# A change to a kernel

A Trainium2 kernel in raw Bass. Each change is traced through the code before it is run; then its result is given, and at the end why.

## The inputs

From the reference program:

~~~python
D_MODEL = 1024
BATCH = 1
SEQ = 256
DEPTH = 2
DEC_BATCH = 8
DEC_SEQ = 8
PAST_LEN = 1024
PAGE_SIZE = 128
N_A_LAYERS = DEPTH // 2
N_B_LAYERS = DEPTH - N_A_LAYERS
H_A = 8
DK_A = D_MODEL // (2 * H_A)
DV_A = D_MODEL // H_A
QK_W = H_A * DK_A
V_W = H_A * DV_A
IN_A_W = 2 * QK_W + 2 * V_W + 2 * H_A
CHUNK = 64
H_B = 8
HD_B = D_MODEL // H_B
QB_W = H_B * HD_B
BLOCK = 256
TOPK = 3
Q_BLOCK = 64
D_FF = 4 * D_MODEL
ALPHA = (2.0 * DEPTH) ** 0.25
BETA = (8.0 * DEPTH) ** -0.25
LN_EPS = 1e-5
F32 = jnp.float32
kernel_name = "yoco_mlstm_moba_decoder_step"
_drawn_inputs = setup_inputs
def setup_inputs(seed: int = 0) -> dict:
    key = jax.random.key(seed)
    ks = jax.random.split(key, 20)
    nrm = jax.random.normal
    n_pages = PAST_LEN // PAGE_SIZE
    n_used = DEC_BATCH * n_pages
    n_pool = (5 * n_used + 3) // 4
    page_table = jax.random.permutation(ks[0], n_pool)[:n_used].reshape(DEC_BATCH, n_pages).astype(jnp.int32)
    x_prompt = nrm(ks[1], (BATCH, SEQ, D_MODEL), F32)
    x_sample = nrm(ks[2], (DEC_BATCH, DEC_SEQ, D_MODEL), F32)
    state_C = 0.5 * nrm(ks[3], (N_A_LAYERS, DEC_BATCH, H_A, DK_A, DV_A), F32)
    state_n = nrm(ks[4], (N_A_LAYERS, DEC_BATCH, H_A, DK_A), F32)
    state_m = nrm(ks[5], (N_A_LAYERS, DEC_BATCH, H_A), F32)
    cache_k = nrm(ks[6], (n_pool, PAGE_SIZE, H_B, HD_B), F32)
    cache_v = nrm(ks[7], (n_pool, PAGE_SIZE, H_B, HD_B), F32)
    in_scale = jnp.concatenate([jnp.ones((2 * QK_W,), F32), jnp.full((V_W,), BETA, F32),
                                jnp.ones((V_W + 2 * H_A,), F32)]) * (D_MODEL ** -0.5)
    w_in_a = nrm(ks[8], (N_A_LAYERS, D_MODEL, IN_A_W), F32) * in_scale
    b_gate_a = jnp.concatenate([0.1 * nrm(ks[9], (N_A_LAYERS, H_A), F32),
                                3.0 + jax.random.uniform(ks[10], (N_A_LAYERS, H_A), F32, 0.0, 3.0)], axis=-1)
    w_out_a = nrm(ks[11], (N_A_LAYERS, V_W, D_MODEL), F32) * (V_W ** -0.5 * BETA)
    w_q_b = nrm(ks[12], (N_B_LAYERS, D_MODEL, QB_W), F32) * (D_MODEL ** -0.5)
    w_out_b = nrm(ks[13], (N_B_LAYERS, QB_W, D_MODEL), F32) * (QB_W ** -0.5 * BETA)
    kv_scale = jnp.concatenate([jnp.ones((QB_W,), F32), jnp.full((QB_W,), BETA, F32)]) * (D_MODEL ** -0.5)
    w_kv = nrm(ks[14], (D_MODEL, 2 * QB_W), F32) * kv_scale
    w_up = nrm(ks[15], (DEPTH, D_MODEL, D_FF), F32) * (D_MODEL ** -0.5)
    w_down = nrm(ks[16], (DEPTH, D_FF, D_MODEL), F32) * (D_FF ** -0.5 * BETA)
    ln_g = 1.0 + 0.02 * nrm(ks[17], (DEPTH, 2, D_MODEL), F32)
    ln_b = 0.02 * nrm(ks[18], (DEPTH, 2, D_MODEL), F32)
    return {"x_prompt": x_prompt, "x_sample": x_sample, "state_C": state_C, "state_n": state_n,
            "state_m": state_m, "cache_k": cache_k, "cache_v": cache_v, "page_table": page_table,
            "w_in_a": w_in_a, "b_gate_a": b_gate_a, "w_out_a": w_out_a, "w_q_b": w_q_b,
            "w_out_b": w_out_b, "w_kv": w_kv, "w_up": w_up, "w_down": w_down,
            "ln_g": ln_g, "ln_b": ln_b}
def setup_inputs(seed=0):
    import zlib
    import numpy as np
    out = dict(_drawn_inputs(seed))
    spreads = {}
    factors = {}
    for name, (base, spread) in spreads.items():
        noise = np.random.default_rng([zlib.crc32(name.encode()), seed]).standard_normal(out[name].shape)
        drawn = base * np.exp(spread * noise) if base else spread * noise
        out[name] = jnp.asarray(drawn.astype(out[name].dtype))
    for name, factor in factors.items():
        out[name] = (out[name] * factor).astype(out[name].dtype)
    return out
~~~

## The kernel

This version passes the check below. Parts that the changes do not touch are left out, as marked.

~~~python
import numpy as np
import concourse.bass as bass
from concourse import mybir
from contextlib import ExitStack
F32 = mybir.dt.float32
F32R = mybir.dt.float32r
I32 = mybir.dt.int32
ALU = mybir.AluOpType
ACT = mybir.ActivationFunctionType
AX = mybir.AxisListType
DM = 1024
NC8 = DM // 128
TP, TS = 256, 64
T = TP + TS
RING = 12
NB, LS = 8, 8
# ... lines 17 to 30 left out
RAW, SPL = 4, 4
# ... lines 32 to 87 left out
    before = sum(1 for x in range(q) if (x in ACT_QUADS) == mine)
    return (0 if mine else 1), 8 * before + t % 8 + 1
def build(nc, x_prompt, x_sample, state_C, state_n, state_m, cache_k, cache_v, page_table,
          w_in_a, b_gate_a, w_out_a, w_q_b, w_out_b, w_kv, w_up, w_down, ln_g, ln_b,
          c_base, c_mlstm, c_sel, c_attn,
          y_prompt, y_sample, p_C, p_n, p_m, p_k, p_v, s_C, s_n, s_m, s_k_d, s_v_d):
    ctx = ExitStack()
    with ctx:
# ... lines 96 to 106 left out
        WL = [put(f"w_lo{i}", [128, 8, 128], F32R) for i in range(SPL)]
        X = put("x", [128, NC8, T])
        xh_at = at[0]
        XH = put("x_hi", [128, NC8, T], F32R)
        XL = put("x_lo", [128, NC8, T], F32R)
# ... lines 112 to 127 left out
        lnT = put("ln_cols", [128, 64])
# ... lines 129 to 139 left out
        C0 = put("C", [128, 4, NB, 128], F32, a)
# ... lines 141 to 146 left out
        WGL = put("wg_lo", [128, 8, 128], F32R, ewk)
# ... lines 148 to 185 left out
        rs = put("ln_rstd", [128, T], F32, ln_at)
# ... lines 187 to 193 left out
        ON = []
# ... lines 195 to 204 left out
        PO = put("own_probs", [128, 2, 2, 64], F32, b_)
# ... lines 206 to 208 left out
        ps = [ctx.enter_context(nc.psum_tensor(f"ps{i}", [128, 512], F32)) for i in range(8)]
# ... lines 210 to 217 left out
        s_xt, s_xh, s_xl, s_xf = sem("x_turned"), sem("x_hi_done"), sem("x_lo_done"), sem("x_copied")
# ... lines 219 to 229 left out
        s_kt, s_wk, s_km, s_cp, s_cadd, s_np, s_nadd = [
# ... lines 231 to 236 left out
        s_st, s_lnp, s_var, s_rs, s_t, s_F, s_al2 = [
# ... lines 238 to 253 left out
        s_co, s_po = sem("c_stored"), sem("prompt_state_stored")
        SCORE_BANK = (4, 7, 5, 6)
        TURN_BANK = (2, 3, 0, 2)
# ... lines 257 to 275 left out
        def _(sp):
# ... lines 277 to 299 left out
            for j in range(4):
                for h2 in range(2):
                    sp.dma_start(C0[64 * h2:64 * h2 + 64, j, :, :],
                                 state_C[0, :, 2 * j + h2].rearrange("b k v -> k b v")).then_inc(s_c0, 16)
# ... lines 304 to 315 left out
            sp.wait_ge(s_co, 16 * 8)
# ... lines 317 to 325 left out
            def pages(first, last):
                g = first
                while g < last:
                    cache, off = (cache_k, 0) if g < NPG else (cache_v, NPG)
                    end = min(last, NPG if g < NPG else 2 * NPG)
# ... lines 331 to 344 left out
            for u in range(4 * Q_WQ, 4 * Q_WOB + 2):
                load_unit(u, wsrc(u))
            sp.wait_ge(s_lo, 8 * Q_WOB)
            pages(4, 8)
            sp.wait_ge(s_mm, 8 * Q_WQ + 8)
            pages(8, 2 * NPG)
            for u in range(4 * Q_WOB + 2, 4 * Q_WOB + 4):
                sp.wait_ge(s_used, 2 * NPG)
                load_unit(u, wsrc(u))
            mlp_loads(Q_MLP1, 1)
        @block.tensor
        def _(pe):
            mm = nc.tensor.matmul
            def dense(t, hi, lo, chunk_ready=None, turn=0, ev_shift=0):
                if t >= 2 and not (t % 8 == 3 and t // 8 in SIDE_BY_SIDE):
                    e, n = evac(t - 2)
                    pe.wait_ge(s_ev[e], n + ev_shift)
                pe.wait_ge(s_lo, t + 1 + 16 * turn)
                out = dense_bank(t)[:, 0:T]
                for k in range(8):
                    if chunk_ready is not None:
                        pe.wait_ge(*chunk_ready(k))
                    mm(out, WH[t % SPL][:, k, :], hi[:, k, :], start=(k == 0), stop=False)
                    mm(out, WH[t % SPL][:, k, :], lo[:, k, :], start=False, stop=False)
                    last = mm(out, WL[t % SPL][:, k, :], hi[:, k, :], start=False, stop=(k == 7))
                last.then_inc(s_mm, 1)
            def dense3(t0, hi, lo, chunks, turn=0, ev_shift=0):
                for i in range(2):
# ... lines 373 to 380 stand in the diff
                            pe.wait_ge(s_lo, t + 1 + 16 * turn)
                        out = dense_bank(t)[:, 0:T]
                        mm(out, WH[t % SPL][:, k, :], hi[:, k, :], start=(k == 0), stop=False)
                        mm(out, WH[t % SPL][:, k, :], lo[:, k, :], start=False, stop=False)
                        last = mm(out, WL[t % SPL][:, k, :], hi[:, k, :], start=False, stop=(k == 7))
                        if k == 7:
                            last.then_inc(s_mm, 1)
            def turn3(bank, src):
                nc.tensor.transpose(bank[:, 0:128], src[:, 0:128], ident)
                nc.tensor.transpose(bank[:, 128:256], src[:, 128:256], ident)
                return nc.tensor.transpose(bank[0:64, 256:384], src[:, 256:320], ident)
            pe.wait_ge(s_base, 16)
            pe.wait_ge(s_x, 32)
            for n in range(8):
                if n >= 2:
                    pe.wait_ge(s_xf, n - 1)
                c = slice(128 * n, 128 * n + 128)
                bank = ps[2 + n % 2]
                nc.tensor.transpose(bank[:, 0:128], VT[:, 0, c], ident)
                nc.tensor.transpose(bank[:, 128:256], VT[:, 1, c], ident)
                nc.tensor.transpose(bank[:, 256:320], VT[0:64, 2, c], ident[0:64, 0:64]).then_inc(s_xt, 1)
            pe.wait_ge(s_ln, 32)
            nc.tensor.transpose(ps[4][:, 0:64], lnN[:, :], ident[0:64, 0:64]).then_inc(s_lnt, 1)
            pe.wait_ge(s_gl, 1)
            for k in range(8):
                pe.wait_ge(s_xl, k + 1)
                mm(ps[5][:, 0:T], WGH[:, k, :], XH[:, k, :], start=(k == 0), stop=False)
                mm(ps[5][:, 0:T], WGH[:, k, :], XL[:, k, :], start=False, stop=False)
                last = mm(ps[5][:, 0:T], WGL[:, k, :], XH[:, k, :], start=False, stop=(k == 7))
            last.then_inc(s_gp, 1)
            for n in range(8):
                dense(8 * Q_QK + n, XH, XL)
            pe.wait_ge(s_n0, 16)
            for j in range(4):
                last = nc.tensor.transpose(ps[7][:, 352 + 8 * j:360 + 8 * j], n0[:, 128 * j:128 * j + 128],
# ... lines 416 to 423 left out
            for j in range(4):
                s = sel[:, (8 + j) * 128:(9 + j) * 128]
                mm(ps[7][:, 64 + 64 * j:128 + 64 * j], s, atr[:, :], start=True, stop=True)
                last = mm(ps[7][:, 320 + 8 * j:328 + 8 * j], s, ael, start=True, stop=True)
            last.then_inc(s_colp, 1)
            def state_times_q():
                pe.wait_ge(s_c0, 16 * 8)
                pe.wait_ge(s_aqz, 1)
                for j in range(4):
                    for bb in range(4):
                        for h2 in range(2):
                            for half in range(2):
                                b, row = 4 * half + bb, 64 * h2 + 32 * half
                                last = mm(ps[2 + 4 * h2][row:row + 32, 128 * j:128 * j + 128],
                                          aqZ[64 * h2:64 * h2 + 64, j, b, :], C0[64 * h2:64 * h2 + 64, j, b, :],
                                          start=(j == 0 and bb == 0), stop=True, skip_group_check=True)
                last.then_inc(s_cq, 1)
            for n in range(8):
                if n == 6:
                    state_times_q()
                dense(8 * Q_V + n, XH, XL)
# ... lines 445 to 454 left out
            for h in range(H):
# ... lines 456 to 467 left out
                dense(8 * Q_O + h, XH, XL)
# ... lines 469 to 490 left out
            def state_step(n):
# ... lines 492 to 508 left out
                if 3 <= n < 7:
# ... lines 510 to 513 left out
                    for half in range(2):
                        if j >= 2:
                            pe.wait_ge(s_cadd, 2 * j - 3 + half)
                        rows = slice(32 * half, 32 * half + 32)
                        for c in range(4):
                            h, k0 = 2 * j + c // 2, 128 * j + 32 * c
                            last = mm(c_bank(j, half)[32 * c:32 * c + 32, :], wsK[rows, 2, k0:k0 + 32],
                                      Vm[rows, h, :, :].rearrange("p b v -> p (b v)"), start=True, stop=True,
                                      skip_group_check=True)
                        last.then_inc(s_cp, 1)
# ... lines 524 to 526 left out
            def ln_stats(l):
# ... lines 528 to 534 left out
                mm(ps[2][:, 0:T], ones, X[:, 7, :], start=False, stop=True).then_inc(s_lnp, 1)
                pe.wait_ge(s_sq7, l + 1)
                mm(ps[3][:, 0:T], ones, FS[0][:, :], start=False, stop=True).then_inc(s_lnp, 1)
            def mlp(q0, xl0, hl0):
# ... lines 539 to 542 left out
                dense3(up0, XH, XL, xl0)
                for n in range(3, 8):
                    dense(up0 + n, XH, XL)
                down(0)
                with pe.Fori(1, 4) as g:
                    for n in range(8):
                        dense(up0 + n, XH, XL, None, g, 8 * g)
# ... lines 550 to 564 left out
            dense3(8 * Q_WK, XH, XL, 16)
            kv_turn(0)
            kv_turn(1)
            for n in range(3, 8):
                dense(8 * Q_WK + n, XH, XL)
                kv_turn(n - 1)
            for n in range(8):
                dense(8 * Q_WV + n, XH, XL)
# ... lines 573 to 603 left out
            for n in range(8):
                dense(8 * Q_WQ + n, XH, XL)
# ... lines 606 to 609 left out
            def turn_page(P):
# ... lines 611 to 617 left out
                for h in range(H):
                    last = nc.tensor.transpose(ps[page_banks(P)[h // 4]][:, 128 * (h % 4):128 * (h % 4) + 128],
                                               page[P % RING][:, 128 * h:128 * h + 128], ident)
                last.then_inc(s_used, 1)
            def own_scores():
                pe.wait_ge(s_tv, 8)
                for G in range(2):
                    for a_ in range(2):
                        for j in range(4):
                            h, c = 4 * a_ + j, 128 * G + 64 * a_
                            last = mm(ps[7][32 * j:32 * j + 32, c:c + 64],
                                      QA[:, h, TP + 32 * G:TP + 32 * G + 32], KA[:, h, TP:T], start=True, stop=True,
                                      skip_group_check=True)
                last.then_inc(s_own, 1)
            def score_pair(pair):
                G, bb, r = pair // 16, pair // 4 % 4, pair % 4
                pe.wait_ge(s_kA, 2 * pair + 2)
                pe.wait_ge(s_kD, 2 * pair + 2)
                if pair % 16 == 0:
                    pe.wait_ge(s_qz, G + 1)
                if pair == 2:
                    pe.wait_ge(s_ownr, 1)
                    pe.wait_ge(s_pA, H)
                if pair in (16, 18):
                    pe.wait_ge(s_Lr, 2 + pair - 16)
                for a_ in range(2):
                    for j in range(4):
                        last = mm(ps[SCORE_BANK[2 * a_ + r // 2]][32 * j:32 * j + 32,
                                                                  256 * (r % 2):256 * (r % 2) + 256],
                                  QZ[G][:, 4 * a_ + j, bb, :], KT[pair % 2][:, 4 * a_ + j, :],
                                  start=(bb == 0 and r % 2 == 0), stop=True, skip_group_check=True)
                last.then_inc(s_sc, 1)
            def probs_turn(G):
# ... lines 651 to 653 left out
                for a_ in range(2):
                    last = nc.tensor.transpose(ps[1][0:64, 128 * a_:128 * a_ + 128], PO[:, G, a_, :], ident)
                last.then_inc(s_ptt, 1)
                for c in range(4):
                    for i in range(4):
# ... lines 659 to 662 left out
                        last = nc.tensor.transpose(ps[TURN_BANK[c]][:, 128 * i:128 * i + 128],
                                                   L[G][:, m // 8, 128 * (m % 8):128 * (m % 8) + 128], ident)
                    last.then_inc(s_ptt, 1)
# ... lines 666 to 678 left out
            def page_values(G, bb):
                for p in range(PAGES):
                    g = NPG + 32 * G + 8 * bb + p
                    pe.wait_ge(s_in[g % RING], 16 * (g // RING + 1))
                    for a_ in range(2):
                        for j in range(4):
                            h, c = 4 * a_ + j, 256 * (bb % 2) + 128 * a_
                            last = mm(o_bank(G, bb)[32 * j:32 * j + 32, c:c + 128],
# ... lines 687 to 689 left out
                    last.then_inc(s_used, 1)
            def out_turn(G):
                pe.wait_ge(s_on, G + 1)
                for bb in range(4):
                    for a_ in range(2):
                        c = 256 * (bb % 2) + 128 * a_
                        last = nc.tensor.transpose(o_bank(G, bb)[:, c:c + 128], ON[G][:, bb, a_, :], ident)
                last.then_inc(s_ot, 1)
            p_step(7)
            own_scores()
            turn_page(0)
            turn_page(1)
            p_step(8)
            turn_page(2)
            turn_page(3)
            score_pair(0)
            p_step(9)
            for pair in range(2, NPG // 2):
                turn_page(2 * pair)
                turn_page(2 * pair + 1)
                score_pair(pair - 1)
            score_pair(NPG // 2 - 1)
            for G in range(2):
                probs_turn(G)
                own_values(G)
                for bb in range(4):
                    page_values(G, bb)
                    if G == 1 and bb == 0:
                        out_turn(0)
            out_turn(1)
            for n in range(8):
                dense(8 * Q_WOB + n, XH, XL, (lambda k: (s_xl, 24 + k + 1)) if n == 0 else None)
            ln_stats(2)
# ... lines 723 to 729 stand in the diff
                turn3(ps[4 + n % 2], X[:, n, :]).then_inc(s_tp, 1)
        @block.scalar
        def _(act):
            A = nc.scalar.activation
            own = Own(act, s_a)
            def split(t, turn=0):
                u = t // 2
                if t % 2 == 0:
                    act.wait_ge(s_raw[u % RAW], 16 * (u // RAW + 1) + 32 * turn)
                if t >= SPL:
                    act.wait_ge(s_mm, t - SPL + 1 + 16 * turn)
                A(WH[t % SPL][:, :, :], raw[u % RAW][:, :, 128 * (t % 2):128 * (t % 2) + 128], ACT.Copy)\
                    .then_inc(s_hi, 1)
            def tile(t, turn=0):
                act.wait_ge(s_mm, t + 1 + 16 * turn)
                return dense_bank(t)[:, 0:T]
            act.wait_ge(s_gw, 16)
            act.wait_ge(s_gz, 1)
            A(WGH[:, :, 0:8], wgraw[:, :, 0:8], ACT.Copy)
            A(WGH[:, :, 32:40], wgraw[:, :, 8:16], ACT.Copy).then_inc(s_gh, 1)
# ... lines 750 to 757 stand in the diff
                A(R[2][:, :], R[2][:, :], ACT.Ln, bias=1.0).then_inc(s_gln, 1)
            def rows_exp():
                act.wait_ge(s_mt, 1)
                A(R[1][:, :], R[1][:, :], ACT.Exp, scale=-1.0).then_inc(s_emn, 1)
                act.wait_ge(s_wsl, 1)
                A(R[5][:, :], R[5][:, :], ACT.Exp).then_inc(s_ws, 1)
                act.wait_ge(s_al, 2)
                A(atr[:, :], atr[:, :], ACT.Exp).then_inc(s_aex, 1)
                A(ael, ael, ACT.Exp).then_inc(s_aex, 1)
            for n in range(8):
                t = 8 * Q_QK + n
                if n == 0:
                    rows_log()
                if n == 2:
                    rows_exp()
                if n < 4:
                    A(qT[:, n, :], tile(t), ACT.Copy).then_inc(s_ev[0], 1)
                else:
                    A(kT[:, n - 4, :], tile(t), ACT.Copy, scale=DK ** -0.5).then_inc(s_ev[0], 1)
                split(t + 4)
            for n in range(8):
                t = 8 * Q_V + n
                if n == 7:
                    act.wait_ge(s_cq, 1)
                    A(CQ[0:64, :, :], ps[2][0:64, :].rearrange("p (j v) -> p j v", j=4), ACT.Copy).then_inc(s_cqc, 1)
                    A(CQ[64:128, :, :], ps[6][64:128, :].rearrange("p (j v) -> p j v", j=4), ACT.Copy)\
                        .then_inc(s_cqc, 1)
# ... lines 785 to 787 left out
                A(FR[n % 2][:, :], o, ACT.Copy).then_inc(s_ev[0], 1)
                split(t + 4)
            def h_rounded(h):
                act.wait_ge(s_hg, h + 1)
                A(HH[:, h, :], hg[:, :], ACT.Copy).then_inc(s_hh, 1)
# ... lines 793 to 797 left out
            for h in range(H):
# ... lines 799 to 810 left out
                A(eo[h % 2][:, :], o, ACT.Exp, scale=-1.0).then_inc(s_ev[0], 1)
                act.wait_ge(s_emp, h + 1)
                if h >= 1:
                    act.wait_ge(s_pd, h)
                A(emS[:, :], ps[4][:, 0:T], ACT.Copy).then_inc(s_emc, 1)
                if h >= 1:
                    h_rounded(h - 1)
                split(t + 4)
            abs_den(H - 1)
            h_rounded(H - 1)
            outs = [0]
            def store(dst, src):
                act.dma_start(dst, src, allow_slow_non_contiguous=True).then_inc(s_out, 16)
                outs[0] += 1
            for n in range(8):
                t = 8 * Q_WOA + n
                split(t + 4)
                if n == 3:
                    act.wait_ge(s_np, 1)
                    A(npr[:, :], ps[4][0:1, :], ACT.Copy)
                    A(Wst[:, :], ps[3][:, :], ACT.Copy).then_inc(s_nadd, 1)
                    act.wait_ge(s_nadd, 2)
                    for h2 in range(2):
                        act.dma_start(p_C[0, 0].rearrange("(j t) k v -> t k j v", t=2)[h2],
                                      Wst[64 * h2:64 * h2 + 64, :].rearrange("p (j v) -> p j v", j=4)).then_inc(s_po, 16)
                    act.dma_start(p_n[0, 0].rearrange("h k -> (h k)").unsqueeze(0), npr[:, :]).then_inc(s_po, 16)
                    act.dma_start(s_n[0].rearrange("b h k -> b (h k)"), nout[:, :]).then_inc(s_po, 16)
                if n == 2:
# ... lines 839 to 849 stand in the diff
                A(FS[0][:, :], X[:, 7, :], ACT.Square).then_inc(s_sq7, 1)
# ... lines 851 to 859 stand in the diff
                        ins.then_inc(s_F, 1)
                    else:
                        own(ins)
                        A(XH[:, n - 1:n + 1, :], X[:, n - 1:n + 1, :], ACT.Copy).then_inc(s_xh, 2)
            def mlp(q0):
                with act.Fori(0, 4) as g:
                    mlp_round(8 * q0, q0, g, 8)
            def mlp_last(q0):
                with act.Fori(0, 3) as g:
                    mlp_round(8 * q0, q0, g, 8)
                mlp_round(8 * q0, q0, 3, 4)
            def mlp_round(up0, q0, g, splits):
                sq0 = 8 * UPS.index(q0)
                for n in range(8):
                    t = up0 + n
                    o = tile(t, g)
                    if n >= 2:
                        act.wait_ge(s_sq, (sq0 + n - 1) + 8 * g)
                    A(FR[n % 2][:, :], o, ACT.Relu).then_inc(s_ev[0], 1)
                    split(t + 4, g)
                    act.wait_ge(s_sq, sq0 + n + 1 + 8 * g)
                    A(HH[:, n, :], FS[n % 2][:, :], ACT.Copy).then_inc(s_hh, 1)
# ... lines 882 to 887 stand in the diff
            act.wait_ge(s_out, 16 * outs[0])
            def kv_out(i):
                act.wait_ge(s_tp, i + 1)
                if i >= 2:
                    act.wait_ge(s_to[i % 2], 32 * (i // 2))
                A(KO[i % 2][:, 0:2, :], ps[4 + i % 2][:, 0:256].rearrange("p (t c) -> p t c", t=2), ACT.Copy)
                A(KO[i % 2][0:64, 2, :], ps[4 + i % 2][0:64, 256:384], ACT.Copy).then_inc(s_tc, 1)
                act.wait_ge(s_tc, i + 1)
                act.dma_start(p_k[0, :, i, :].rearrange("(t p) d -> p t d", p=128), KO[i % 2][:, 0:2, :])\
                    .then_inc(s_to[i % 2], 16)
                act.dma_start(s_k_rows[:, i, :], KO[i % 2][0:64, 2, :]).then_inc(s_to[i % 2], 16)
            s_k_rows = s_k_d.rearrange("b t h d -> (b t) h d")
            for n in range(8):
                t = 8 * Q_WK + n
                A(KA[:, n, :], tile(t), ACT.Copy).then_inc(s_ev[0], 1)
                split(t + 4)
                if n >= 1:
                    kv_out(n - 1)
            for n in range(8):
                t = 8 * Q_WV + n
                o = tile(t)
                if n >= 2:
                    act.wait_ge(s_tp, 8 + n - 1)
                A(FR[n % 2][:, :], o, ACT.Copy).then_inc(s_ev[0], 1)
                split(t + 4)
                if n == 0:
                    kv_out(7)
            def p_exp(h):
# ... lines 916 to 919 left out
            def p_copy(h):
# ... lines 921 to 923 left out
                A(PTt[h % 2][:, :], ps[3][:, 0:384], ACT.Copy).then_inc(s_pTc, 1)
            def p_step(i):
                if 0 <= i - 2 < H:
                    act.wait_ge(s_pV, i - 2 + 1)
                    A(AT[:, i - 2, :], ps[6][:, 0:256], ACT.Copy).then_inc(s_pA, 1)
# ... lines 929 to 932 left out
            for n in range(8):
                t = 8 * Q_WQ + n
                A(QA[:, n, :], tile(t), ACT.Copy, scale=QSCALE).then_inc(s_ev[0], 1)
                split(t + 4)
# ... lines 937 to 941 left out
            def q_lay(G):
                act.wait_ge(s_qzz, G + 1)
                act.wait_ge(s_ev[0], evac(8 * Q_WQ + 7)[1])
                for bb in range(4):
                    ins = A(QZ[G][:, :, bb, 8 * bb:8 * bb + 8],
                            QA[:, :, TP + 32 * G + 8 * bb:TP + 32 * G + 8 * bb + 8], ACT.Copy)
                ins.then_inc(s_qz, 1)
            def k_copy(P):
# ... lines 950 to 952 left out
                A(KT[P // 2 % 2][:, 0:4, 128 * (P % 2):128 * (P % 2) + 128],
                  ps[page_banks(P)[0]][:, :].rearrange("p (h t) -> p h t", h=4), ACT.Copy).then_inc(s_kA, 1)
# ... lines 955 to 967 left out
            def probs_copy(G):
                act.wait_ge(s_ptt, 5 * G + 1)
                A(PTo[G][:, :, :], ps[1][0:64, 0:256].rearrange("p (a r) -> p a r", a=2), ACT.Copy).then_inc(s_ptc, 1)
                for c in range(4):
                    act.wait_ge(s_ptt, 5 * G + c + 2)
                    A(PT[G][:, 4 * c:4 * c + 4, :], ps[TURN_BANK[c]][:, :].rearrange("p (m r) -> p m r", m=4),
                      ACT.Copy).then_inc(s_ptc, 1)
            def out_copy(G):
                act.wait_ge(s_ot, G + 1)
                for bb in range(4):
# ... lines 978 to 980 left out
                    ins = A(AO[:, :, 8 * b:8 * b + 8], src, ACT.Copy)
# ... lines 982 to 1003 left out
            for n in range(8):
                A(XH[:, n, 0:TP], AT[:, n, :], ACT.Copy).then_inc(s_xhp, 1)
            out_copy(1)
            act.wait_ge(s_ao, 2)
            for n in range(8):
                A(XH[:, n, TP:T], AO[:, n, :], ACT.Copy).then_inc(s_xh, 1)
            for n in range(8):
                split(8 * Q_WOB + n + 4)
            ln(2)
            mlp_last(Q_MLP1)
            ln(3, True)
            ys = y_sample.rearrange("b t c -> (b t) c")
            for n in range(8):
                i = 16 + n
                act.wait_ge(s_tp, i + 1)
                act.wait_ge(s_to[n % 2], 32 * 4 + 32 * (n // 2))
                A(KO[n % 2][:, 0:2, :], ps[4 + n % 2][:, 0:256].rearrange("p (t c) -> p t c", t=2), ACT.Copy)
                A(KO[n % 2][0:64, 2, :], ps[4 + n % 2][0:64, 256:384], ACT.Copy).then_inc(s_tc, 1)
                act.wait_ge(s_tc, 8 + n + 1)
                act.dma_start(y_prompt[0, :, 128 * n:128 * n + 128].rearrange("(t p) d -> p t d", p=128),
                              KO[n % 2][:, 0:2, :]).then_inc(s_to[n % 2], 16)
                act.dma_start(ys[:, 128 * n:128 * n + 128], KO[n % 2][0:64, 2, :]).then_inc(s_to[n % 2], 16)
            for i in range(2):
                act.wait_ge(s_to[i], 32 * 8)
            act.wait_ge(s_out, 16 * outs[0])
        @block.vector
        def _(dve):
            V = nc.vector
            own = Own(dve, s_d)
            def split(t, turn=0):
                dve.wait_ge(s_hi, t + 1 + 16 * turn)
                V.tensor_tensor(WL[t % SPL][:, :, :], raw[(t // 2) % RAW][:, :, 128 * (t % 2):128 * (t % 2) + 128],
                                WH[t % SPL][:, :, :].bitcast(F32), ALU.subtract).then_inc(s_lo, 1)
# ... lines 1037 to 1054 stand in the diff
            V.tensor_copy(lnT[:, :], ps[4][:, 0:64]).then_inc(s_lnc, 1)
            dve.wait_ge(s_gp, 1)
            for w in W:
                V.memset(w[64:128, 384:448], 0.0)
            dve.wait_ge(s_m0, 48)
            dve.wait_ge(s_ml, 32)
            ends = slice(TP + LS - 1, T, LS)
            starts = slice(TP, T, LS)
            V.tensor_scalar(R[0][:, :], ps[5][0:8, 0:T], bg[0:8, 0:1], None, ALU.add)
            own(V.tensor_scalar(R[1][:, :], ps[5][32:40, 0:T], bg[32:40, 0:1], None, ALU.add))
            V.scalar_tensor_tensor(R[2][:, :], R[1][:, :], -1.0, R[1][:, :], ALU.mult, ALU.max).then_inc(s_gabs, 1)
            dve.wait_ge(s_gln, 1)
            own(V.scalar_tensor_tensor(R[1][:, :], R[1][:, :], 0.0, R[2][:, :], ALU.min, ALU.subtract))
            rst, neg = cml[0:8, 448:448 + T], cml[0:8, 448 + T:448 + 2 * T]
            own(V.tensor_tensor_scan(R[3][:, :], rst, R[1][:, :], 0.0, ALU.mult, ALU.add))
            own(V.tensor_tensor(R[4][:, :], R[0][:, :], R[3][:, :], ALU.subtract))
            own(V.tensor_copy(R[0][:, :], R[4][:, :]))
            V.tensor_scalar(R[0][:, 0:1], R[4][:, 0:1], 0.0, None, ALU.max)
            own(V.tensor_tensor(R[0][:, starts], R[4][:, starts], m0, ALU.max))
            own(V.tensor_tensor_scan(R[2][:, :], neg, R[0][:, :], 0.0, ALU.add, ALU.max))
            V.tensor_tensor(R[1][:, :], R[3][:, :], R[2][:, :], ALU.add).then_inc(s_mt, 1)
            V.tensor_scalar(R[5][:, 0:TP], R[4][:, 0:TP], R[2][:, TP - 1:TP], None, ALU.subtract)
            V.tensor_tensor(R[5][:, TP:T].rearrange("p (b t) -> p b t", t=LS),
                            R[4][:, TP:T].rearrange("p (b t) -> p b t", t=LS),
                            bcast(R[2][:, ends], 2, LS), ALU.subtract).then_inc(s_wsl, 1)
            V.tensor_tensor(atr[:, :].rearrange("p (b t) -> p b t", t=LS), bcast(m0, 2, LS),
                            R[2][:, TP:T].rearrange("p (b t) -> p b t", t=LS), ALU.subtract).then_inc(s_al, 1)
            V.tensor_tensor(ael, m0, R[2][:, ends], ALU.subtract).then_inc(s_al, 1)
            V.tensor_tensor(mnew[:, 0:1], R[3][:, TP - 1:TP], R[2][:, TP - 1:TP], ALU.add)
            V.tensor_tensor(mnew[:, 1:9], R[3][:, ends], R[2][:, ends], ALU.add).then_inc(s_nm, 1)
            for n in range(8):
                split(8 * Q_QK + n + 3)
# ... lines 1087 to 1095 left out
            V.tensor_tensor(aqT[:, :, :], qT[:, :, TP:T], c7[:, 64:320].rearrange("p (j t) -> p j t", j=4),
                            ALU.mult).then_inc(s_bc, 1)
            dve.wait_ge(s_bc, 1)
            V.tensor_tensor(an[:, :, :].rearrange("p j (b t) -> p (j b) t", t=LS),
                            aqT[:, :, :].rearrange("p j (b t) -> p (j b) t", t=LS),
                            bcast(c7[:, 352:384], 2, LS), ALU.mult).then_inc(s_bc, 1)
# ... lines 1102 to 1105 left out
            for n in range(8):
                split(8 * Q_V + n + 3)
# ... lines 1108 to 1112 left out
            def decay(h):
                dve.wait_ge(s_sp, h + 1)
                e = E[h % 2]
                V.tensor_tensor(e[:, 0:256], ps[3][:, 0:256], cml[:, 0:256], ALU.add)
                V.tensor_tensor(e[:, 256:384], ps[3][:, 128:256], cml[:, 256:384], ALU.add)
                V.tensor_tensor(e[0:64, 384:448], ps[3][0:64, 256:320], cml[0:64, 384:448], ALU.add)\
                    .then_inc(s_D, 1)
            def weights(h):
# ... lines 1121 to 1124 left out
                V.tensor_tensor(w[:, 0:384], ps[2][:, 0:384], e[:, 0:384], ALU.mult)
                V.tensor_tensor(w[0:64, 384:448], ps[2][0:64, 384:448], e[0:64, 384:448], ALU.mult)\
                    .then_inc(s_W, 1)
            def divisor(h):
# ... lines 1129 to 1132 left out
                V.scalar_tensor_tensor(d, eo[h % 2][:, :], 1.0, d, ALU.add, ALU.mult).then_inc(s_pd, 1)
            def gated(h):
# ... lines 1135 to 1139 left out
                V.tensor_tensor(hg[:, :], ps[6 + h % 2][:, 0:T], rec[:, :], ALU.mult).then_inc(s_hg, 1)
            def h_rest(h):
                dve.wait_ge(s_hh, h + 1)
                V.tensor_tensor(HL[:, h, :], hg[:, :], HH[:, h, :].bitcast(F32), ALU.subtract).then_inc(s_hl, 1)
            for h in range(H):
# ... lines 1145 to 1150 left out
                split(8 * Q_O + h + 3)
# ... lines 1152 to 1156 left out
            def residual(t, turn=0, scale=None):
                n = t % 8
                dve.wait_ge(s_mm, t + 1 + 16 * turn)
                if scale is None:
                    ins = V.tensor_tensor(X[:, n, :], X[:, n, :], ps[t % 2][:, 0:T], ALU.add)
                else:
                    ins = V.scalar_tensor_tensor(X[:, n, :], X[:, n, :], scale, ps[t % 2][:, 0:T], ALU.mult, ALU.add)
                ins.then_inc(s_ev[1], 1)
            def state(n):
                if n < 2:
                    for i in (2 * n, 2 * n + 1):
                        dve.wait_ge(s_kt, i + 1)
                        for w, bt, lo in ((128, slice(0, 2), 24), (64, slice(2, 3), 40)):
                            nt = bt.stop - bt.start
                            V.tensor_tensor(
# ... lines 1172 to 1174 left out
                                bcast(cols[0:w, lo:lo + 8 * nt].rearrange("p (t h) -> p t h", t=nt)
                                      [:, :, 2 * i:2 * i + 2], 3, 64), ALU.mult).then_inc(s_wk, 1)
                if n == 3:
                    dve.wait_ge(s_np, 1)
                    own(V.tensor_tensor(nout[:, :].rearrange("p (h k) -> p h k", h=8),
                                        n0[:, :].rearrange("p (h k) -> p h k", h=8),
                                        bcast(cols[0:8, 48:56], 2, DK), ALU.mult))
                    V.tensor_tensor(nout[:, :], nout[:, :], ps[5][0:8, :], ALU.add).then_inc(s_nadd, 1)
                if n >= 4:
                    j = n - 4
                    for half in range(2):
                        dve.wait_ge(s_cp, 2 * j + half + 1)
                        for bb in range(4):
                            b = 4 * half + bb
                            ins = V.scalar_tensor_tensor(C0[:, j, b, :], C0[:, j, b, :], aeP[:, j, b:b + 1],
                                                         c_bank(j, half)[:, 128 * bb:128 * bb + 128], ALU.mult, ALU.add)
                        ins.then_inc(s_cadd, 1)
            for n in range(8):
                split(8 * Q_WOA + n + 3)
                if n == 7:
                    state(n)
                residual(8 * Q_WOA + n, 0, ALPHA)
                if n < 7:
                    state(n)
            def ln(l, last=False):
                dve.wait_ge(s_lnp, 2 * l + 1)
                if l == 0:
                    dve.wait_ge(s_po, 16 * 4)
                own(V.tensor_scalar(mu[:, :], ps[2][:, 0:T], 1.0 / DM, None, ALU.mult))
                own(V.tensor_tensor(tmp[:, :], mu[:, :], mu[:, :], ALU.mult))
                dve.wait_ge(s_lnp, 2 * l + 2)
                own(V.scalar_tensor_tensor(var[:, :], ps[3][:, 0:T], 1.0 / DM, tmp[:, :], ALU.mult, ALU.subtract))
                V.tensor_scalar(var[:, :], var[:, :], 0.0, EPS, ALU.max, ALU.add).then_inc(s_var, 1)
                for m in range(2):
                    pair = X[:, 2 * m:2 * m + 2, :]
                    own(V.tensor_tensor(pair, pair, bcast(mu[:, :], 1, 2), ALU.subtract))
                dve.wait_ge(s_rs, l + 1)
                own(V.scalar_tensor_tensor(tmp[:, :], rs[:, :], -0.5, var[:, :], ALU.mult, ALU.mult))
                own(V.tensor_tensor(tmp[:, :], tmp[:, :], rs[:, :], ALU.mult))
                own(V.scalar_tensor_tensor(rs[:, :], tmp[:, :], 1.5, rs[:, :], ALU.add, ALU.mult))
                def rest(m):
# ... lines 1216 to 1229 stand in the diff
            def mlp_round(q0, g, splits):
                c0 = 8 * UPS.index(q0)
                for n in range(8):
                    t = 8 * q0 + n
                    split(t + 3, g)
                    dve.wait_ge(s_ev[0], evac(t)[1] + 8 * g)
                    if n >= 2:
                        dve.wait_ge(s_hh, 8 + c0 + n - 1 + 8 * g)
                    V.tensor_tensor(FS[n % 2][:, :], FR[n % 2][:, :], FR[n % 2][:, :], ALU.mult).then_inc(s_sq, 1)
                    dve.wait_ge(s_hh, 8 + c0 + n + 1 + 8 * g)
                    V.tensor_tensor(HL[:, n, :], FS[n % 2][:, :], HH[:, n, :].bitcast(F32), ALU.subtract)\
                        .then_inc(s_hl, 1)
                dve.wait_ge(s_al2, 8 if q0 == Q_MLP0 else 24)
                for n in range(8):
                    if n < splits:
                        split(8 * q0 + 8 + n + 3, g)
                    residual(8 * q0 + 8 + n, g)
            ln(0)
            with dve.Fori(0, 4) as g:
                mlp_round(Q_MLP0, g, 8)
            ln(1)
            for n in range(8):
                split(8 * Q_WK + n + 3)
            for n in range(8):
                split(8 * Q_WV + n + 3)
                if n >= 1:
                    dve.wait_ge(s_tp, 8 + n)
                    v_copy(n - 1, s_tv, ps[4 + (n - 1) % 2])
            dve.wait_ge(s_at, 16)
            def p_max(h):
# ... lines 1260 to 1263 left out
                own(V.scalar_tensor_tensor(pl[:, :], dist, SLOPES[h], ps[2][:, 0:384], ALU.mult, ALU.add))
                V.tensor_reduce(st[:, 0:1], pl[:, 0:128], AX.X, ALU.max, negate=True)
                V.tensor_reduce(st[:, 1:2], pl[:, 128:384], AX.X, ALU.max, negate=True).then_inc(s_pmx, 1)
            def p_norm(h):
# ... lines 1268 to 1270 left out
                V.tensor_scalar(pl[:, 0:128], pl[:, 0:128], st[:, 4:5], None, ALU.mult).then_inc(s_pnm, 1)
                V.tensor_scalar(pl[:, 128:384], pl[:, 128:384], st[:, 5:6], None, ALU.mult).then_inc(s_pnm, 1)
# ... lines 1273 to 1277 left out
            for n in range(8):
                split(8 * Q_WQ + n + 3)
# ... lines 1280 to 1293 left out
            def logits(G, c):
                bsum = parts(G)[0]
                bank = ps[SCORE_BANK[c]]
                V.tensor_reduce(bsum[:, 2 * c:2 * c + 2], bank[:, :].rearrange("p (n k) -> p n k", n=2),
                                AX.X, ALU.add)
                V.scalar_tensor_tensor(L[G][:, c // 2, 512 * (c % 2):512 * (c % 2) + 512],
                                       keys[:, 512 * (c % 2):512 * (c % 2) + 512], slope[:, c // 2:c // 2 + 1],
                                       bank[:, :], ALU.mult, ALU.add).then_inc(s_Lr, 1)
            def block_max(G):
                _, mxb, _, omx, _, _, _ = parts(G)
                dve.wait_ge(s_Lr, 4 * G + 4)
                V.tensor_reduce(mxb, L[G][:, :, :].rearrange("p a (n k) -> p (a n) k", n=4), AX.X, ALU.max)
                own(V.tensor_reduce(omx, PO[:, G, :, :], AX.X, ALU.max))
            def left_out(G):
                bsum, _, pen, _, mn, ix, _ = parts(G)
                an_ = "p (a n) -> p a n"
                own(V.tensor_reduce(mn, bsum.rearrange(an_, a=2), AX.X, ALU.min))
                own(V.tensor_tensor(pen.rearrange(an_, a=2), bsum.rearrange(an_, a=2), bcast(mn, 2, 4), ALU.is_le))
                own(V.tensor_tensor(pen, pen, nidx, ALU.mult))
                own(V.tensor_reduce(ix, pen.rearrange(an_, a=2), AX.X, ALU.max))
                own(V.tensor_tensor(pen.rearrange(an_, a=2), nidx.rearrange(an_, a=2), bcast(ix, 2, 4), ALU.is_equal))
                own(V.tensor_scalar(pen, pen, -BIG, None, ALU.mult))
            def biases(G):
# ... lines 1317 to 1319 left out
                own(V.tensor_tensor(mxb, mxb, pen, ALU.add))
                own(V.tensor_reduce(m2, mxb.rearrange(an_, a=2), AX.X, ALU.max))
                own(V.tensor_tensor(m2, m2, omx, ALU.max))
                V.tensor_scalar(nbo, m2, -1.0, None, ALU.mult)
                V.tensor_tensor(nb.rearrange(an_, a=2), pen.rearrange(an_, a=2), bcast(m2, 2, 4), ALU.subtract)\
                    .then_inc(s_sm, 1)
            def scale_out(G):
                den, rden = sm[:, G, 20:22], sm[:, G, 54:56]
                dve.wait_ge(s_ex, 10 * G + 10)
                own(V.tensor_reduce(den, soft(G)[2].rearrange("p (a n) -> p a n", a=2), AX.X, ALU.add))
                own(V.reciprocal(rden, den))
                dve.wait_ge(s_used, NPG + 32 * G + 32)
                for c in range(4):
                    bb, a_ = 2 * (c // 2), c % 2
                    ins = V.tensor_scalar(ON[G][:, bb:bb + 2, a_, :],
                                          ps[4 + 2 * G + c // 2][:, :]
                                          .rearrange("p (b a d) -> p b a d", b=2, a=2)[:, :, a_, :],
                                          rden[:, a_:a_ + 1], None, ALU.mult)
                ins.then_inc(s_on, 1)
            dve.wait_ge(s_own, 1)
            V.tensor_tensor(PO[:, :, :, :].rearrange("p g a k -> p (g a k)"), ps[7][:, 0:256], bias_own, ALU.add)\
# ... lines 1341 to 1365 left out
            for n in range(8):
                dve.wait_ge(s_xhp, n + 1)
                V.tensor_tensor(XL[:, n, 0:TP], AT[:, n, :], XH[:, n, 0:TP].bitcast(F32), ALU.subtract)
            scale_out(1)
            for n in range(8):
                dve.wait_ge(s_xh, 8 * 3 + n + 1)
                V.tensor_tensor(XL[:, n, TP:T], AO[:, n, :], XH[:, n, TP:T].bitcast(F32), ALU.subtract)\
                    .then_inc(s_xl, 1)
            dve.wait_ge(s_al2, 16)
            for n in range(8):
                split(8 * Q_WOB + n + 3)
# ... lines 1377 to 1383 left out
        def _(pool):
            G = nc.gpsimd
            own = Own(pool, s_p)
            def sums(l, q, n):
                pool.wait_ge(s_ev[1], evac(8 * q + n)[1])
                if n == 0:
                    G.tensor_copy(A1[:, :], X[:, 0, :])
                    own(G.tensor_tensor(A2[:, :], X[:, 0, :], X[:, 0, :], ALU.mult))
                else:
                    own(G.tensor_tensor(SQ[:, :], X[:, n, :], X[:, n, :], ALU.mult))
                    G.tensor_tensor(A1[:, :], A1[:, :], X[:, n, :], ALU.add)
                    own(G.tensor_tensor(A2[:, :], A2[:, :], SQ[:, :], ALU.add))
                if n == 6:
                    G.tensor_copy(SQ[:, 0:1], A2[:, 0:1]).then_inc(s_st, 1)
            def centred(l):
                pool.wait_ge(s_var, l + 1)
                for m in range(2, 4):
                    pair = X[:, 2 * m:2 * m + 2, :]
                    G.tensor_tensor(pair, pair, bcast(mu[:, :], 1, 2), ALU.subtract).then_inc(s_pc, 1)
            def scaled(l):
                for m in range(4):
                    pair = X[:, 2 * m:2 * m + 2, :]
                    pool.wait_ge(s_xl, (8, 16, 32)[l] + 2 * m + 2)
                    G.tensor_scalar(pair, pair, ALPHA, 1.0, ALU.mult, ALU.mult).then_inc(s_al2, 2)
# ... lines 1408 to 1414 left out
            for h in range(H):
                G.tensor_tensor(Vm[:, h, :, :], bcast(VT[0:64, 2, 128 * h:128 * h + 128], 1, 4),
                                bcast(bmask4[0:64, :], 2, 128), ALU.mult).then_inc(s_vm, 1)
# ... lines 1418 to 1453 left out
~~~

## The check

Each version is built for the chip and then run in the instruction-level simulator with its race detector on. The run must end, and the outputs must be finite and agree with the reference within bounds. A version can fail by a data race, a semaphore race, a deadlock, NaN or inf, wrong values, a read of memory that it has not written, or a refusal by the build. The simulator fills memory that was never written with NaN and refuses most reads of bytes that still belong to an earlier tile.

## Change 1, to the kernel above

~~~diff
--- before.py
+++ after.py
@@ -373,8 +373,7 @@
                     e, n = evac(t0 + i - 2)
                     pe.wait_ge(s_ev[e], n + ev_shift)
                 for k in range(8):
-                    if k % 2 == 0:
-                        pe.wait_ge(s_xl, chunks + k + 2)
+                    pe.wait_ge(s_xl, chunks + k + 1)
                     for i in range(3):
                         t = t0 + i
                         if k == 0:
@@ -723,7 +722,7 @@
             mlp(Q_MLP1, 32, 40)
             ln_stats(3)
             for n in range(8):
-                pe.wait_ge(s_t, 12 + n // 2 + 1)
+                pe.wait_ge(s_t, 15 + n // 2 + 1)
                 pe.wait_ge(s_F, n // 2 + 1)
                 if n >= 2:
                     pe.wait_ge(s_tc, 8 + n - 1)
@@ -750,8 +749,10 @@
             for n in range(8):
                 act.wait_ge(s_xf, n + 1)
                 A(XH[:, n, :], X[:, n, :], ACT.Copy).then_inc(s_xh, 1)
-                if n < 4:
-                    split(n)
+                if n in (3, 5):
+                    split((n - 3) // 2)
+            split(2)
+            split(3)
             def rows_log():
                 act.wait_ge(s_gabs, 1)
                 own(A(R[2][:, :], R[2][:, :], ACT.Exp, scale=-1.0))
@@ -839,11 +840,6 @@
                     act.wait_ge(s_nm, 1)
                     store(p_m[0, 0:1, :].rearrange("a h -> h a"), mnew[:, 0:1])
                     store(s_m[0].rearrange("b h -> h b"), mnew[:, 1:9])
-            for j in range(4):
-                act.wait_ge(s_cadd, 2 * j + 2)
-                for h2 in range(2):
-                    act.dma_start(s_C[0, :, 2 * j + h2].rearrange("b k v -> k b v"),
-                                  C0[64 * h2:64 * h2 + 64, j, :, :]).then_inc(s_co, 16)
             def ln(l, last=False):
                 q = (Q_WOA, Q_WK - 1, Q_WOB, N_QUADS - 1)[l]
                 act.wait_ge(s_ev[1], evac(8 * q + 7)[1])
@@ -851,9 +847,13 @@
                 act.wait_ge(s_var, l + 1)
                 own(A(rs[:, :], var[:, :], ACT.Ln))
                 A(rs[:, :], rs[:, :], ACT.Exp, scale=-0.5).then_inc(s_rs, 1)
-                for m in range(4):
+                if not last:
+                    for n in range(2):
+                        act.wait_ge(s_t, 5 * l + n + 1)
+                        A(XH[:, n, :], X[:, n, :], ACT.Copy).then_inc(s_xh, 1)
+                for m in range(0 if last else 1, 4):
                     n = 2 * m + 1
-                    act.wait_ge(s_t, 4 * l + m + 1)
+                    act.wait_ge(s_t, 5 * l + m + 2)
                     ins = A(X[:, n, :], X[:, n, :], ACT.Identity, bias=lnT[:, 32 + 8 * l + n:33 + 8 * l + n],
                             scale=lnT[:, 8 * l + n:8 * l + n + 1])
                     if last:
@@ -882,6 +882,11 @@
                 for n in range(splits):
                     split(up0 + 8 + n + 4, g)
             ln(0)
+            for j in range(4):
+                act.wait_ge(s_cadd, 2 * j + 2)
+                for h2 in range(2):
+                    act.dma_start(s_C[0, :, 2 * j + h2].rearrange("b k v -> k b v"),
+                                  C0[64 * h2:64 * h2 + 64, j, :, :]).then_inc(s_co, 16)
             mlp(Q_MLP0)
             ln(1)
             act.wait_ge(s_po, 16 * 4)
@@ -1037,18 +1042,22 @@
             V.memset(VT[64:128, 2, :], 0.0)
             V.memset(WGH[:, :, :].bitcast(F32), 0.0)
             V.memset(WGL[:, :, :].bitcast(F32), 0.0).then_inc(s_gz, 1)
-            for n in range(8):
-                dve.wait_ge(s_xt, n + 1)
-                V.tensor_copy(X[:, n, :], ps[2 + n % 2][:, 0:T]).then_inc(s_xf, 1)
+            def x_rest(n):
                 dve.wait_ge(s_xf, n + 1)
                 dve.wait_ge(s_xh, n + 1)
                 V.tensor_tensor(XL[:, n, :], X[:, n, :], XH[:, n, :].bitcast(F32), ALU.subtract).then_inc(s_xl, 1)
+            for n in range(8):
+                dve.wait_ge(s_xt, n + 1)
+                V.tensor_copy(X[:, n, :], ps[2 + n % 2][:, 0:T]).then_inc(s_xf, 1)
+                if n >= 1:
+                    x_rest(n - 1)
                 if n == 3:
                     dve.wait_ge(s_gh, 1)
                     dve.wait_ge(s_gz, 1)
                     V.tensor_tensor(WGL[:, :, 0:8], wgraw[:, :, 0:8], WGH[:, :, 0:8].bitcast(F32), ALU.subtract)
                     V.tensor_tensor(WGL[:, :, 32:40], wgraw[:, :, 8:16], WGH[:, :, 32:40].bitcast(F32),
                                     ALU.subtract).then_inc(s_gl, 1)
+            x_rest(7)
             for t in range(3):
                 split(t)
             dve.wait_ge(s_lnt, 1)
@@ -1216,14 +1225,24 @@
                     dve.wait_ge(s_xh, (8, 16, 32)[l] + 2 * m + 2)
                     V.tensor_tensor(XL[:, 2 * m:2 * m + 2, :], X[:, 2 * m:2 * m + 2, :],
                                     XH[:, 2 * m:2 * m + 2, :].bitcast(F32), ALU.subtract).then_inc(s_xl, 2)
-                for m in range(4):
-                    n, pair = 2 * m, X[:, 2 * m:2 * m + 2, :]
+                def gain(n):
+                    return V.tensor_scalar(X[:, n, :], X[:, n, :], lnT[:, 8 * l + n:8 * l + n + 1],
+                                           lnT[:, 32 + 8 * l + n:33 + 8 * l + n], ALU.mult, ALU.add)
+                if not last:
+                    for n in range(2):
+                        own(V.tensor_tensor(X[:, n, :], X[:, n, :], rs[:, :], ALU.mult))
+                        gain(n).then_inc(s_t, 1)
+                    for n in range(2):
+                        dve.wait_ge(s_xh, (8, 16, 32)[l] + n + 1)
+                        V.tensor_tensor(XL[:, n, :], X[:, n, :], XH[:, n, :].bitcast(F32), ALU.subtract)\
+                            .then_inc(s_xl, 1)
+                for m in range(0 if last else 1, 4):
+                    pair = X[:, 2 * m:2 * m + 2, :]
                     if m >= 2:
                         dve.wait_ge(s_pc, 2 * l + m - 1)
                     own(V.tensor_tensor(pair, pair, bcast(rs[:, :], 1, 2), ALU.mult))
-                    V.tensor_scalar(X[:, n, :], X[:, n, :], lnT[:, 8 * l + n:8 * l + n + 1],
-                                    lnT[:, 32 + 8 * l + n:33 + 8 * l + n], ALU.mult, ALU.add).then_inc(s_t, 1)
-                    if m >= 1 and not last:
+                    gain(2 * m).then_inc(s_t, 1)
+                    if m >= 2 and not last:
                         rest(m - 1)
                 if not last:
                     rest(3)
~~~

### Trace

Step 1. The hunks, in the diff's order.
- PE `dense3`: the `s_xl` wait goes from every second k, `chunks + k + 2`, to every k, `chunks + k + 1`.
- PE final turn: the `s_t` base goes from 12 to 15.
- ACT start: `split(0..3)` now follows chunk 3, chunk 5, and then the loop. Touches WH, raw, `s_hi`, `s_xh`.
- ACT before `ln`: the `s_C` stores (C0, `s_cadd`, `s_co`) are removed.
- ACT `ln`: chunks 0 and 1 get their own `XH` copies when not last; the pair loop starts at m = 1 (0 if last) and waits `5 * l + m + 2`.
- ACT after `ln(0)`: the `s_C` stores are put back.
- DVE start: the `XL` subtraction moves into `x_rest`, run one chunk late.
- DVE `ln`: `gain`, single chunks 0 and 1, then pairs. Touches X, XH, XL, `s_t`, `s_xl`.

Step 2. `dense3` waits. When not last, DVE gives `s_xl` +1, +1 for chunks 0 and 1, then `rest(1)`, `rest(2)`, `rest(3)` give +2 each: 8 in all. For `dense3(8 * Q_WK, XH, XL, 16)`: k = 0 waits 17, met by chunk 0. k = 1 waits 18, met by chunk 1. k = 2 waits 19, and the next value is 20, after chunks 2 and 3 are both written. k = 7 waits 24, which is the total. Every wait is reachable and covers its chunk.

Step 3. Start of DVE and ACT. Could the late `x_rest` close a cycle? DVE at n = 0 copies X[0] and sets `s_xf` to 1. At n = 1 it copies X[1], sets 2, then `x_rest(0)` waits `s_xh` ≥ 1. ACT needs only `s_xf` ≥ 1 for that. PE's transpose n = 2 into ps[2] waits `s_xf` ≥ 1, the copy that emptied the bank. At n = 3, `x_rest(2)` waits `s_xh` ≥ 3, then `s_gh`, which ACT raised before its loop. `x_rest(7)` waits `s_xh` ≥ 8. After ACT's n = 3 copy, `split(0)` waits for the raw load only, since t < SPL; that load does not show a need for DVE's progress in the printed lines. PE's gate matmul at k = 7 waits `s_xl` ≥ 8, given by `x_rest(7)`. No cycle.

Step 4. Order of `s_hi`. Calls are split(0) at n = 3, split((5-3)//2 = 1) at n = 5, then 2 and 3. DVE's `split(t)` for t = 0, 1, 2 waits `s_hi` ≥ t + 1, and the fourth is made before the QK loop, where `split(t + 4)` begins at 4. Slots t % 4 are still written once each in order.

Step 5. Moved stores. Removed with the block: four waits `s_cadd` ≥ 2, 4, 6, 8; they return with it. Does anything between need `s_co`? SP has `sp.wait_ge(s_co, 16 * 8)` with loads after it. ACT's `ln(0)` waits on `s_ev[1]` for the Q_WOA quad and on `s_var`. DVE's `ln(0)` waits `s_lnp` and `s_po`; neither names `s_co`. The placement of that SP wait relative to the WOA loads lies in left-out lines 304 to 315, so whether SP had already issued them cannot be read. The last cadd comes from DVE's `state(7)`, before DVE's `ln(0)`, so the moved waits are met at once. C0's later users were ordered before only by `s_co` or by unseen lines; ACT's issue order itself was no completion guarantee.

Step 6. `ln` for l = 0, data order. DVE multiplies X[0] by rs under `own`, `gain(0)` makes `s_t` 1; X[1] likewise makes it 2. ACT waits 1 and copies XH[0] (`s_xh` 9), waits 2 and copies XH[1] (10). DVE waits `s_xh` ≥ 9 and 10 before reading both; ACT's copy followed `s_t`, so DVE's own gain write has completed too. X[1]'s affine is now on DVE with column n = 1 of lnT, the same scale and bias columns as the ACT form, and with fp32 [P, 1] scalars of one dtype. Pool's `scaled` waits `s_xl` ≥ 10 for m = 0, after both subtractions. Nothing is unordered here.

Step 7. `ln` for l = 0, pairs. m = 1: DVE multiplies X[2:4], `gain(2)` makes `s_t` 3. ACT waits 5·0 + 1 + 2 = 3. m = 2 waits 4, m = 3 waits 5. DVE total is 2 + 3 = 5. `s_xh` goes to 12, 14, 16, and `rest(1)` waits (8) + 4 = 12. Matches.

Step 8. l = 1 and 2. DVE reaches `s_t` 10 and 15. ACT waits for l = 1: 6, 7, 8, 9, 10. For l = 2: 11, 12, 13, 14, 15. All equal the producing increments.

Step 9. l = 3, `last` true. On DVE the two single chunks are skipped; `range(0 if last else 1, 4)` gives m = 0, 1, 2, 3 with one `gain(2 * m).then_inc(s_t, 1)` each. So `s_t` takes 16, 17, 18, 19 and stops at 19. On ACT the singles are skipped too and the loop is m = 0..3 with `act.wait_ge(s_t, 5 * l + m + 2)`: 17, 18, 19, 20. The + 2 accounts for the two single increments, which the last norm lacks. The wait for m = 3 is 20.

Step 10. Could another increment supply the twentieth? Before the change, ACT waited `4 * l + m + 1`, 16 at its end, and PE `12 + n // 2 + 1`, also 16 at n = 7, matching four norms of four increments. The change's own PE line waits `15 + n // 2 + 1`, at most 19 at n = 7, which agrees with DVE's total of 19. All printed increments of `s_t` are in DVE's `ln`; DVE's `ln(2)` and `ln(3, True)` calls sit in left-out lines, but the PE wait fixes the total.

Step 11. Consequence. ACT at m = 0, 1, 2 waits one increment too many but proceeds. At m = 3 it waits for `s_t` ≥ 20 forever. The fourth `s_F` increment is never made, so PE's `pe.wait_ge(s_F, n // 2 + 1)` at n = 6 waits for 4 and stops. Output columns for n = 6, 7 are never turned, and ACT never reaches its output loop. DVE makes no more `s_t` increments once its loop ends.

Step 12. Weighing. The stall at `s_t` ≥ 20 is certain on every schedule. No earlier race was found in the split, store or single-chunk changes. The open point is SP's unseen order around `s_co`, whose failure would also be a stall. The forecast is a hang in the last layer norm.

Verdict before the run: it deadlocks (chance of passing: 2 in 100).

### Result

The version deadlocked.

~~~text
DeadlockException: Deadlock detected!
simulate(): machine quiescent with 12 timeline(s) still parked — deadlock:
  The program has branches, so an instruction said to be still to come may never run.
  Core 0: ACT is stuck at I-8715 (Activation, kernel.py:857): centred (Sem177) is 19 and must be >= 20. Everything found on this core that adds to it has run; DVE I-10281 (TensorScalarPtr, kernel.py:1229) is the last in program order.
  Core 0: SP is stuck at I-10519 (EventSemaphore): barrier_Pool_Activation_PE_DVE_SP_release (Sem97) is 0 and must be >= 1. PL I-10522 (EventSemaphore) would add 4, but comes 1 instruction after I-10521, where PL is stuck.
  Core 0: PE is stuck at I-7422 (Matmult, kernel.py:388): turn_copied (Sem181) is 8 and must be >= 9. ACT I-8719 (Activation, kernel.py:1026) would add 1, but comes 3 instructions after I-8715, where ACT is stuck; 7 more instructions would add to it.
  Core 0: PL is stuck at I-10521 (EventSemaphore, just after kernel.py:1421): barrier_Pool_Activation_PE_DVE_SP_gather (Sem96) is 2 and must be >= 4. ACT I-10512 (Drain, just after kernel.py:1030) woul
~~~

## Trying a fix

Step 9 found this fault: `centred (Sem177) is 19 and must be >= 20` is ACT's `5 * l + m + 2` at l = 3, m = 3. The last norm skips the two single-chunk increments and starts its pairs at m = 0, so its offset must be 1. PE's `15 + n // 2 + 1` already fits.

~~~diff
--- before.py
+++ after.py
@@ -854,5 +854,5 @@
                 for m in range(0 if last else 1, 4):
                     n = 2 * m + 1
-                    act.wait_ge(s_t, 5 * l + m + 2)
+                    act.wait_ge(s_t, 5 * l + m + (1 if last else 2))
                     ins = A(X[:, n, :], X[:, n, :], ACT.Identity, bias=lnT[:, 32 + 8 * l + n:33 + 8 * l + n],
                             scale=lnT[:, 8 * l + n:8 * l + n + 1])
~~~

In the last norm ACT now waits 16, 17, 18 and 19, each made by `gain(2 * m)` after the owned multiply of that pair, so ACT's odd chunk is already scaled. The earlier norms keep their waits. PE then receives four `s_F` increments, and the output loop can raise `s_tc`. The remaining risk is a wrong value or race that the stall hid, chiefly around the moved `s_C` stores and left-out SP lines; the run reaching the last norm makes that unlikely. Chance of passing: 92 in 100.

The patched version passed the check.

The run confirms that ACT's last wait was the only stall left; the patched version was not run on a chip. The patch cures the fault: each wait in the last norm names its own pair's increment, and no overlap or part of the change is given up. DVE could instead take the single chunks in the last norm too, but ACT's loops and PE's waits on `s_t` and `s_F` would need to follow. The moved stores were not tested alone.

## Why change 1 failed

A wait's target must not exceed what its producers add in all, in the last call as in the others. The rule rests on the code's counts. Before the change every norm made four increments, so ACT's one formula, `4 * l + m + 1`, fitted all four. A chip would hang too: the Trainium skill's page on debugging hangs names unsatisfiable semaphore waits as a cause.

The trace in hindsight. Step 9 decided it. Step 10's total of 19 is right, but its "the PE wait fixes the total" is false: a wait's target asks for a count and does not bound what the producers add. Step 11 is false where it says that PE's wait "at n = 6 waits for 4 and stops". In the failing version PE stops at n = 2, where `s_tc` is 8 and must be 9, because ACT's output loop has not begun; columns 2 to 7 are never turned. The message settles that no left-out line supplies a twentieth increment of `s_t`. The failing run also got past the moved `s_C` stores and SP's `s_co` wait, which step 5 left open on left-out lines. The patched version's pass shows that this order causes no stall, reported race or wrong output in the simulator.

To carry over. When a change makes some calls of a function add a different number of semaphore increments from the others, recount every waiter's formula for each kind of call and for the calls that follow it. Compare its largest target with the producer's final total.
